# A change to a kernel

A Trainium2 kernel in Tile. Each change is traced through the code before it is run; then its result is given, and at the end why.

## The inputs

From the reference program:

~~~python
D_MODEL = 1024
BATCH = 1
SEQ = 512
DEPTH = 1
HEAD_DIM = 64
N_HEADS = D_MODEL // HEAD_DIM
SWA_Q_HEADS = 3 * N_HEADS // 8
NSA_Q_HEADS = SWA_Q_HEADS
FOX_HEADS = N_HEADS - SWA_Q_HEADS - NSA_Q_HEADS
KV_HEADS = 2
GQA_GROUP = SWA_Q_HEADS // KV_HEADS
Q_BLOCK = 128
SWA_WINDOW = 128
CMP_BLOCK = 32
CMP_STRIDE = 16
SEL_BLOCK = 64
SEL_TOP_N = 8
NSA_WINDOW = 512
SEL_Q_CHUNK = 32
SEL_FORCE = 1.0e4
FORGET_BIAS_INIT = 3.0
N_EXPERTS = 32
TOP_K = 4
D_EXPERT = D_MODEL
SWIGLU_LIMIT = 7.0
SWIGLU_ALPHA = 1.702
MOE_BLOCK = 128
LN_EPS = 1e-5
FOX_W = FOX_HEADS * HEAD_DIM
SWA_QW = SWA_Q_HEADS * HEAD_DIM
NSA_QW = NSA_Q_HEADS * HEAD_DIM
KV_W = KV_HEADS * HEAD_DIM
COL_SIZES = (FOX_W, FOX_W, FOX_W, FOX_HEADS,
             SWA_QW, KV_W, KV_W,
             NSA_QW, KV_W, KV_W, KV_W, KV_W, KV_W, KV_W, 3 * NSA_Q_HEADS)
N_IN_COLS = sum(COL_SIZES)
FOX_F_OFFSET = 3 * FOX_W
kernel_name = "hybrid_fox_swa_nsa_moe_deepnorm"
_drawn_inputs = setup_inputs
def setup_inputs(seed: int = 0) -> dict:
    key = jax.random.key(seed)
    ks = jax.random.split(key, 18)
    beta = (8.0 * DEPTH) ** -0.25
    L, D = DEPTH, D_MODEL
    def nrm(k, shape, scale):
        return scale * jax.random.normal(k, shape, jnp.float32)
    x = nrm(ks[0], (BATCH, SEQ, D), 1.0)
    w_in = nrm(ks[1], (L, D, N_IN_COLS), D ** -0.5)
    b_in = nrm(ks[2], (L, N_IN_COLS), 0.01).at[:, FOX_F_OFFSET:FOX_F_OFFSET + FOX_HEADS].add(FORGET_BIAS_INIT)
    sinks = nrm(ks[3], (L, SWA_Q_HEADS), 0.5)
    cmp_pe = nrm(ks[4], (L, 2, CMP_BLOCK, HEAD_DIM), 0.02)
    cmp_w1 = nrm(ks[5], (L, 2, CMP_BLOCK * HEAD_DIM, HEAD_DIM), (CMP_BLOCK * HEAD_DIM) ** -0.5)
    cmp_w2 = nrm(ks[6], (L, 2, HEAD_DIM, HEAD_DIM), HEAD_DIM ** -0.5)
    w_out = nrm(ks[7], (L, D, D), beta * D ** -0.5)
    ln1_g = 1.0 + nrm(ks[8], (L, D), 0.02)
    ln1_b = nrm(ks[9], (L, D), 0.02)
    router_w = nrm(ks[10], (L, D, N_EXPERTS), D ** -0.5)
    router_b = nrm(ks[11], (L, N_EXPERTS), 0.01)
    w_gate_up = nrm(ks[12], (L, N_EXPERTS, D, 2 * D_EXPERT), D ** -0.5)
    b_gate_up = nrm(ks[13], (L, N_EXPERTS, 2 * D_EXPERT), 0.01)
    w_down = nrm(ks[14], (L, N_EXPERTS, D_EXPERT, D), beta * D_EXPERT ** -0.5)
    b_down = nrm(ks[15], (L, N_EXPERTS, D), 0.01)
    ln2_g = 1.0 + nrm(ks[16], (L, D), 0.02)
    ln2_b = nrm(ks[17], (L, D), 0.02)
    return {"x": x, "w_in": w_in, "b_in": b_in, "sinks": sinks,
            "cmp_pe": cmp_pe, "cmp_w1": cmp_w1, "cmp_w2": cmp_w2, "w_out": w_out,
            "ln1_g": ln1_g, "ln1_b": ln1_b, "router_w": router_w, "router_b": router_b,
            "w_gate_up": w_gate_up, "b_gate_up": b_gate_up, "w_down": w_down,
            "b_down": b_down, "ln2_g": ln2_g, "ln2_b": ln2_b}
def setup_inputs(seed=0):
    import zlib
    import numpy as np
    out = dict(_drawn_inputs(seed))
    spreads = {}
    factors = {'sinks': 4.712,
     'cmp_pe': 8.0,
     'router_b': 3.604,
     'b_gate_up': 8.0,
     'b_down': 8.0,
     'ln2_g': 2.858,
     'ln2_b': 2.874}
    for name, (base, spread) in spreads.items():
        noise = np.random.default_rng([zlib.crc32(name.encode()), seed]).standard_normal(out[name].shape)
        drawn = base * np.exp(spread * noise) if base else spread * noise
        out[name] = jnp.asarray(drawn.astype(out[name].dtype))
    for name, factor in factors.items():
        out[name] = (out[name] * factor).astype(out[name].dtype)
    return out
~~~

## The kernel

This version passes the check below. Parts that the changes do not touch are left out, as marked.

~~~python
from contextlib import ExitStack
import concourse.bass as bass
import concourse.tile as tile
from concourse import mybir
from concourse._compat import with_exitstack
FT = mybir.dt.float32
I32 = mybir.dt.int32
BF = mybir.dt.bfloat16
FR = mybir.dt.float32r
U32 = mybir.dt.uint32
AF = mybir.ActivationFunctionType
OP = mybir.AluOpType
# ... lines 13 to 15 left out
P = 128
S = 512
D = 1024
NT = S // P
HD = 64
NC_CMP = 31
NE = 32
TOPK = 4
SL, NG, NQ = 32, 3, 4
CAP = SL * NG
G = 3 * NE
# ... lines 27 to 46 left out
def layer(ctx, tc, x, w_in, b_in, sinks, cmp_pe, cmp_w1, cmp_w2, w_out, ln1_g, ln1_b,
# ... lines 48 to 52 left out
    consts = ctx.enter_context(tc.tile_pool(name="consts", bufs=1))
    dpool = ctx.enter_context(tc.tile_pool(name="dpool", bufs=1, space=DRAM))
    x1d = dpool.tile([S * NQ, 256], FT, name="x1d")
    accd = dpool.tile([S * NQ, 256], FT, name="accd")
    chunks = []
    order = []
    for e in range(NE + 1):
        if e < NE:
            order += [("gu", e, k) for k in range(8)]
        if e > 0:
            order += [("dn", e - 1, n) for n in range(4)]
    wt = {}
    state = {"next": 0}
    def fetch(pool, pin=False):
        kind, e, k = order[state["next"]]
        t = pool.tile([P, 2, 1024], FT, name="wring", tag="wring")
        if kind == "gu":
# ... lines 70 to 79 left out
    def ring_pool(n):
        p = ctx.enter_context(tc.tile_pool(name=f"ring{len(slots)}", bufs=n, side="left", reuse_waits="tile"))
        slots.extend([p] * n)
    def x1_pool():
        p = ctx.enter_context(tc.tile_pool(name="x1p", bufs=1, side="left", reuse_waits="tile"))
        return (p.tile([P, NT, 1024], FT, name="x1all"), p.tile([G, 2048], BF, name="bpart"),
                p.tile([G, NE], BF, name="bsel"))
# ... lines 87 to 89 left out
    routing, x1all, bpart, bsel = attention(tc, locals())
    moe(ctx, tc, locals())
def attention(tc, env):
# ... lines 93 to 98 left out
    def pool(stack, name, bufs=1, **kw):
        return stack.enter_context(tc.tile_pool(name=name, bufs=bufs, side="right" if stack is right else "left",
# ... lines 101 to 107 left out
    psum = right.enter_context(tc.tile_pool(name="psum", bufs=2, space=PSUM))
    late = ExitStack()
    mix_n = late.enter_context(tc.tile_pool(name="mix_n", bufs=1, side="right", reuse_waits="tile"))
    wp = late.enter_context(tc.tile_pool(name="wp", bufs=3, side="right", reuse_waits="tile"))
    nsa = ExitStack()
    nsap = nsa.enter_context(tc.tile_pool(name="nsap", bufs=1, side="right", reuse_waits="tile"))
    proj = ExitStack()
    xp = proj.enter_context(tc.tile_pool(name="xp", bufs=1, side="left"))
    cmp_ = ExitStack()
    cp = cmp_.enter_context(tc.tile_pool(name="cmp", bufs=1, side="left"))
# ... lines 118 to 128 left out
    def load_piece(segs, k0=0, k1=8):
        n = sum(m for _, m in segs)
        raw = wp.tile([P, 1096], FT, name="raw", tag="raw", bufs=2)
        v = raw[:, :(k1 - k0) * n].rearrange("p (k c) -> p k c", c=n)
        o = 0
        for c0, m in segs:
            nc.sync.dma_start(v[:, :, o:o + m], win[:, k0:k1, c0:c0 + m])
            o += m
        return raw, n, k1 - k0
# ... lines 138 to 198 left out
    def proj_t(c0, row):
# ... lines 200 to 203 left out
        ps = psum.tile([P, S], FT, name="pjt", tag="pj")
        for q in ((0, 256), (256, S)) if row == R_NKC else ((0, S),):
            qs = slice(*q)
            for k in range(8):
                for n_, (a, b) in enumerate(((wh, xh), (wh, xl), (wl, xh))):
                    nc.tensor.matmul(ps[:, qs], a[:, k, :], b[:, k, qs], start=(k == 0 and n_ == 0),
                                     stop=(k == 7 and n_ == 2))
        t = work.tile([P, S], FT, name="q32", tag="q32", bufs=2)
        nc.scalar.activation(t, ps, AF.Identity, bias=bscl[:, row:row + 1], scale=scl[:, row:row + 1])
        return t
    HALF = [slice(0, HD), slice(HD, P)]
    def query_pair(c0, row, dst0, dst1, eng=nc.vector):
        t = proj_t(c0, row)
        for h, d in enumerate((dst0, dst1)):
# ... lines 218 to 220 left out
    def key_pair(c0, row, dst0, dst1, eng=nc.vector):
        t = proj_t(c0, row)
        for h, (dh, dl) in enumerate((dst0, dst1)):
# ... lines 224 to 228 left out
    def proj_v(segs, dst, bias):
        n = sum(m for _, m in segs)
        halves = [split_piece(load_piece(segs, 4 * a, 4 * a + 4)) for a in range(2)]
        for t in range(NT):
            ps = psum.tile([P, S], FT, name="pjv", tag="pj")
            for k in range(8):
                wh, wl = halves[k // 4]
                ts = slice(t * P, (t + 1) * P)
                for n_, (a, b) in enumerate(((xh, wh), (xh, wl), (xl, wh))):
                    nc.tensor.matmul(ps[:, :n], a[:, k, ts], b[:, k % 4, :], start=(k == 0 and n_ == 0),
                                     stop=(k == 7 and n_ == 2))
            nc.vector.tensor_add(dst[:, t, :], ps[:, :n], bias)
# ... lines 241 to 250 left out
    for u, (c0, row) in enumerate(((C_NKC, R_NKC), (C_NVC, R_NVC))):
# ... lines 252 to 254 left out
        w1c.append(w1t)
# ... lines 256 to 260 left out
        xs.append(x2)
# ... lines 262 to 278 left out
    for u in range(2):
        blk = cp.tile([P, 16, 2, NC_CMP], FT, name="blk", tag="c4", bufs=6)
        for h in range(2):
            src = xs[u][:, h]
            wnd = bass.AP(tensor=src.tensor, offset=src.offset, ap=[list(src.ap[0]), [2, 16], [16, NC_CMP]])
            (nc.gpsimd if h else nc.vector).tensor_tensor(blk[:, :, h, :], wnd,
                                                          peT[:, u, :, None].to_broadcast([P, 16, NC_CMP]), op=OP.add)
# ... lines 286 to 327 left out
    for a, m in ((0, 4), (1, 2)):
# ... lines 329 to 334 left out
        cst.append(t)
# ... lines 336 to 347 left out
    nc.vector.tensor_tensor(cmf, cmf, nmc[:, :, None].to_broadcast([P, 24, 32]), op=OP.subtract)
# ... lines 349 to 355 left out
    nc.vector.tensor_tensor(cmf, cmf, dnc.rearrange("p i h -> p (i h)")[:, :, None].to_broadcast([P, 24, 32]),
# ... lines 357 to 367 left out
    def scores(q, ks, i, k0, n, extra=None):
        ps = psum.tile([P, S], FT, name="sc", tag="sc", bufs=3)
        ops = [(q[:, i * P:(i + 1) * P], k[:, k0:k0 + n]) for k in ks] + ([extra] if extra else [])
        for n_, (a, b) in enumerate(ops):
            nc.tensor.matmul(ps[:, :n], a, b, start=(n_ == 0), stop=(n_ == len(ops) - 1))
        return ps
    def soft(ps, n, bias, slope, init, nm, den, pr=None):
        if pr is None:
            pr = work.tile([P, S], FT, name="pr", tag="pr", bufs=6)
        nc.vector.tensor_tensor_reduce(pr[:, :n], ps, bias, slope, init, OP.add, OP.min, nm)
        nc.scalar.activation(pr[:, :n], pr[:, :n], AF.Exp, bias=nm, scale=-1.0, accum_out=den)
        return pr
    def probs_t(pr, n, r, pool=False, more=None):
        if pool:
            nc.gpsimd.tensor_tensor(pr[:, :n], pr[:, :n], r.to_broadcast([P, n]), op=OP.mult)
# ... lines 383 to 387 left out
        if more is not None:
            sb = more.tile([P, S], FT, name="ptn", tag="ptn", bufs=PTN)
# ... lines 390 to 406 left out
    for i in range(NT):
        n = (i + 1) * P
        ot = psum.tile([P, S], FT, name="ot", tag="ot", bufs=1)
        for c in range(3):
# ... lines 411 to 413 left out
            for h in range(2):
                hh = 2 * c + h
                for b in range(2):
                    ps = scores(nq[hh], [k[hh // 3][:, b] for k in (nkh, nkl)], i, 0, n)
                    prs[h][b] = soft(ps[:, :n], n, bn[:, S - n:], NSA_SL[hh], 1e38, nm[:, h, b:b + 1],
# ... lines 419 to 439 left out
    fp = fox.enter_context(tc.tile_pool(name="fox", bufs=1, side="left", reuse_waits="tile"))
# ... lines 441 to 458 left out
    for h in range(4):
        for t in range(NT):
            nc.tensor.matmul(cps[32 * h:32 * (h + 1), t * P:], lf[:, t, h:h + 1].to_broadcast([P, 32]),
# ... lines 462 to 467 left out
    part = fp.tile([P, S], BF, name="cpart")
    dec = fp.tile([P, S], BF, name="dec")
    nc.vector.tensor_copy(part, cr)
    nc.gpsimd.tensor_tensor(cr, cr, part, op=OP.subtract)
    nc.vector.tensor_scalar(dec, part, sel[:, 0:1], None, op0=OP.mult)
    for j in (1, 2):
        part = fp.tile([P, S], BF, name="cpart")
        nc.vector.tensor_copy(part, cr)
        if j == 1:
            nc.gpsimd.tensor_tensor(cr, cr, part, op=OP.subtract)
        nc.vector.scalar_tensor_tensor(dec, part, sel[:, j:j + 1], dec, op0=OP.mult, op1=OP.add)
# ... lines 479 to 485 left out
    mix_fs = mixs.enter_context(tc.tile_pool(name="mix_fs", bufs=1, side="right", reuse_waits="tile"))
    mfh = mix_fs.tile([P, 5, S], FR, name="mfh")
    mfl = mix_fs.tile([P, 5, S], FR, name="mfl")
    for i in range(NT):
        n = (i + 1) * P
        ot = psum.tile([P, S], FT, name="ot", tag="ot", bufs=1)
        for c in range(2):
# ... lines 493 to 495 left out
            for h in range(2):
                hh = 2 * c + h
                r = slice(32 * hh, 32 * (hh + 1))
                ps = scores(fq[hh], fk[hh], i, 0, n, (routing.on[r, :], dec[r, :n]))
                prs.append(soft(ps[:, :n], n, mz[:, S - n:], 1.0, 1e38, nm[:, h:h + 1], den[:, h:h + 1]))
# ... lines 501 to 510 left out
    sp = swa.enter_context(tc.tile_pool(name="swa", bufs=1, side="right", reuse_waits="tile"))
# ... lines 512 to 518 left out
    nc.vector.tensor_scalar(bs, bd, float(P), BIG, op0=OP.is_ge, op1=OP.mult)
# ... lines 520 to 534 left out
    x1all, bpart, bsel = env["x1_pool"]()
    env["ring_pool"](NA[0])
    outq = []
    def load_out(q):
        cs = slice(q * 256, (q + 1) * 256)
        for a in range(2):
# ... lines 541 to 543 left out
            outq.append((raw, 256, 4))
# ... lines 545 to 547 left out
    for j, src in enumerate((env["ln1_g"], env["ln1_b"])):
# ... lines 549 to 554 left out
    for j, src in enumerate((env["ln1_g"], env["ln1_b"])):
        nc.sync.dma_start(gbr[8 * j:8 * j + 8, :], src.rearrange("o (k p) -> (o k) p", p=P))
    for i in range(NT):
        k0 = max(0, i - 1) * P
        n = (i + 1) * P - k0
        ot = psum.tile([P, S], FT, name="ot", tag="ot", bufs=1)
        for c in range(3):
# ... lines 562 to 564 left out
            for h in range(2):
                hh = 2 * c + h
                ps = scores(sq[hh], skt[hh // 3], i, k0, n)
                prs.append(soft(ps[:, :n], n, bs[:, 256 - n:], SWA_SL[hh], nsink[:, hh:hh + 1], nm[:, h:h + 1],
# ... lines 569 to 577 left out
            for j in range(nb):
                for h in range(2):
                    v0 = (2 * c + h) // 3 * HD
                    nc.tensor.matmul(ot[HALF[h], c * P:(c + 1) * P], sv[:, k0 // P + j, v0:v0 + HD],
                                     pts[h][:, j * P:(j + 1) * P], start=(j == 0), stop=(j == nb - 1))
        mix_out(ot, 3, mfh, mfl, 2, i)
    sel = rsm.tile([G, NE], FT, name="esel")
    nc.vector.tensor_reduce(sel, ident[:G, :G].rearrange("p (j e) -> p e j", j=3), AX.X, OP.add)
    nc.vector.tensor_copy(bsel, sel)
    for c in range(4):
# ... lines 588 to 591 left out
        nc.scalar.copy(bpart[:, cs], r[:G, :])
        nc.vector.tensor_tensor(r[:G, :], r[:G, :], bpart[:, cs], op=OP.subtract)
        for j in (1, 2):
            nc.scalar.copy(bpart[j * NE:(j + 1) * NE, cs], r[j * NE:(j + 1) * NE, :])
        j = slice(2 * NE, G)
        nc.vector.tensor_tensor(r[j, :], r[j, :], bpart[j, cs], op=OP.subtract)
        nc.scalar.copy(bpart[j, cs], r[j, :])
# ... lines 599 to 602 left out
    def fold():
# ... lines 604 to 607 left out
        for j in range(2):
            for k in range(8):
                nc.tensor.matmul(rps[:, j * NE:(j + 1) * NE], gbT[:, j, k:k + 1].to_broadcast([P, P]), rw[:, k, :],
# ... lines 611 to 613 left out
        nc.vector.tensor_tensor(rw, rw, gbT[:, 0, :, None].to_broadcast([P, 8, NE]), op=OP.mult)
    x1t = [[None, None] for _ in range(NT)]
    def turn(t, q):
        a, k0 = q // 2, q % 2 * 2
        if k0 == 0:
# ... lines 619 to 624 left out
        nc.scalar.copy(x1t[t][a][:, k0:k0 + 2], pt[:, :256].rearrange("p (k q) -> p k q", k=2))
    def router(t, rs):
# ... lines 627 to 632 left out
        routing.pick(small, work, psum, t, lg)
    NORM = ["pp", "vv", "pp", "vp"]
    def norm(t, mv, rs):
# ... lines 636 to 644 left out
        nc.sync.dma_start(env["x1d"].rearrange("(s c) d -> s (c d)", c=NQ)[t * P:(t + 1) * P, :], x1all[:, t, :])
# ... lines 646 to 650 left out
    def product(q, t, rows, first, last, ps, parts):
        ts = slice(t * P, (t + 1) * P)
        for r in rows:
            mh, ml, c = mix[r]
            wh, wl = parts[r // 4]
            for n_, (a, b) in enumerate(((mh, wh), (mh, wl), (ml, wh))):
                nc.tensor.matmul(ps, a[:, c, ts], b[:, r % 4, :], start=(first and r == rows[0] and n_ == 0),
                                 stop=(last and r == rows[-1] and n_ == 2), skip_group_check=True)
    def residual(q, t, ps):
        cs = slice(q * 256, (q + 1) * 256)
        nc.vector.scalar_tensor_tensor(x1all[:, t, cs], x1all[:, t, cs], ALPHA, ps, op0=OP.mult, op1=OP.add)
        nc.vector.bn_stats(st[:, t, q, :], x1all[:, t, cs])
    for q in range(4):
        parts = [split_piece(outq.pop(0)) for _ in range(2)]
# ... lines 665 to 671 left out
        if q < 3:
            pss = [psum.tile([P, 2, 256], FT, name="op", tag="pj") for _ in range(2)]
            halves = ([5, 6, 7, 4], [0, 1, 2, 3]) if q == 0 else ([4, 5, 6, 7], [0, 1, 2, 3])
            for n_, rows in enumerate(halves):
                for t in range(NT):
                    product(q, t, rows, n_ == 0 and t % 2 == 0, n_ == 1, pss[t // 2][:, t % 2], parts)
# ... lines 678 to 680 left out
        else:
# ... lines 682 to 691 left out
            for t in range(NT):
                ps = psum.tile([P, S], FT, name="op", tag="pj")
                product(q, t, list(range(8)), True, True, ps[:, :256], parts)
                residual(q, t, ps[:, :256])
# ... lines 696 to 706 left out
    return routing, x1all, bpart, bsel
class Routing:
    def __init__(self, tc, pool, dist):
# ... lines 710 to 712 left out
        self.msk = pool.tile([P, NT, NE], BF, name="msk")
        self.pos = pool.tile([P, NE, NT], FT, name="pos")
        self.val = pool.tile([P, NE, NT, 5], BF, name="val")
# ... lines 716 to 721 left out
        self.us = pool.tile([P, P], BF, name="us")
# ... lines 723 to 727 left out
        self.ix0 = pool.tile([P, 1, NG], I32, name="ix0")
        self.gw0 = pool.tile([P, 1, NG], FT, name="gw0")
        self.on = pool.tile([P, P], BF, name="on")
        nc.gpsimd.memset(self.on, 1.0)
        self.slot = pool.tile([P, NG * P], BF, name="slot")
        nc.gpsimd.iota(self.slot, pattern=[[SL, NG], [0, NQ], [1, SL]], base=0, channel_multiplier=0, **kw)
# ... lines 734 to 740 left out
        nc.vector.tensor_scalar(self.cm, self.cm, -float(NQ), None, op0=OP.add)
        self.big = pool.tile([P, 1], FT, name="big")
        nc.vector.tensor_scalar(self.big, pio, float(NQ * S), self.cm, op0=OP.add, op1=OP.subtract)
    def pick(self, small, work, psum, t, lg):
# ... lines 745 to 747 left out
        nc.vector.max(v8, lg)
        nc.vector.max_index(i8, v8, lg)
        idf = small.tile([P, TOPK], FT, name="idf", tag="idf")
        nc.vector.tensor_copy(idf, i8[:, :TOPK])
        oh = small.tile([P, NE, TOPK], FT, name="oh", tag="oh", bufs=2)
        nc.vector.tensor_tensor(oh, self.ie[:, :, None].to_broadcast([P, NE, TOPK]),
                                idf[:, None, :].to_broadcast([P, NE, TOPK]), op=OP.is_equal)
        mf = self.mf[:, t, :]
        nc.vector.tensor_reduce(mf, oh, AX.X, OP.add)
        nc.vector.tensor_copy(msk[:, t, :], mf)
        pp = psum.tile([P, 512], FT, name="pp", tag="sc", bufs=3)
        for u in range(t + 1):
            nc.tensor.matmul(pp[:, :NE], self.us if u == t else self.on, msk[:, u, :], start=(u == 0), stop=(u == t))
        val = self.val[:, :, t, :]
        nc.vector.tensor_scalar(val[:, :, 0], mf, self.tokp, None, op0=OP.mult)
        nc.scalar.activation(val[:, :, 1], mf, AF.Copy, scale=float(512 * t))
        nc.vector.tensor_copy(self.pos[:, :, t], pp[:, :NE])
        if t == 0:
            self.a0 = [work.tile([P, 2, NG * P], BF, name="a0", tag=tag, bufs=bufs) for tag, bufs in (("q32", 2), ("ptsb", 3))]
        self.places(self.a0[t // 2][:, t % 2:t % 2 + 1], self.pos[:, 0, t:t + 1])
        nm = small.tile([P, 1], FT, name="nmx", tag="nmx")
        nc.vector.tensor_scalar(nm, v8[:, 0:1], -1.0, None, op0=OP.mult)
        nc.scalar.activation(self.gd[:, t, :], lg, AF.Exp, bias=nm)
    def gates_of(self, pool, work):
        nc, gd = self.nc, self.gd
        gs = pool.tile([P, NT], FT, name="gs")
        r1 = work.tile([P, NT * NE], FT, name="r1", tag="q32", bufs=2).rearrange("p (t e) -> p t e", t=NT)
        part = [self.val[:, :, :, 2 + j].rearrange("p e t -> p t e") for j in range(3)]
        self.tc.keep_in_program_order(nc.vector.tensor_tensor(gd, gd, self.mf, op=OP.mult))
        nc.vector.tensor_reduce(gs, gd, AX.X, OP.add)
        nc.vector.reciprocal(gs, gs)
        nc.vector.tensor_tensor(gd, gd, gs[:, :, None].to_broadcast([P, NT, NE]), op=OP.mult)
        nc.vector.tensor_copy(part[0], gd)
        nc.vector.tensor_tensor(r1, gd, part[0], op=OP.subtract)
        nc.vector.tensor_copy(part[1], r1)
        nc.vector.tensor_tensor(part[2], r1, part[1], op=OP.subtract)
        self.collect(2, 3)
        nc.vector.tensor_copy(self.v0[:, 0, :, 2:], self.ip[:, :5 * NG].rearrange("p (g v) -> p g v", v=5)[:, :, 2:])
        self.gates(pool, self.v0, 1, self.gw0)
    def places(self, a, pos, pin=False):
        n = pos.shape[1]
        ins = self.nc.vector.tensor_tensor(a, self.slot[:, None, :].to_broadcast([P, n, NG * P]),
                                           pos[:, :, None].to_broadcast([P, n, NG * P]), op=OP.is_equal)
        if pin:
            self.tc.keep_in_program_order(ins)
        return a
    def listed(self, ip, o, a, val, c0=0, n=5):
        for g in range(NG):
            for t in range(NT):
                self.nc.tensor.matmul(ip[:, o + 5 * g + c0:o + 5 * g + c0 + n],
                                      a(t)[:, g * P:(g + 1) * P],
                                      val[:, t, c0:c0 + n], start=(t == 0), stop=(t == NT - 1))
    def collect(self, c0, n):
        self.listed(self.ip, 0, lambda t: self.a0[t // 2][:, t % 2], self.val[:, 0], c0, n)
    def first(self, pool, psum):
        self.ip = psum.tile([P, 512], FT, name="ip0", tag="ot", bufs=1)
        self.v0 = pool.tile([P, 1, NG, 5], FT, name="v0")
        self.collect(0, 2)
        self.nc.vector.tensor_copy(self.v0[:, 0, :, :2],
                                   self.ip[:, :5 * NG].rearrange("p (g v) -> p g v", v=5)[:, :, :2])
        self.rows(pool, self.v0, 1, self.ix0)
    def rows(self, pool, v, n, ix):
        nc = self.nc
        inv = pool.tile([P, n, NG], FT, name="inv", tag="inv")
        nc.vector.tensor_scalar(inv, v[:, :, :, 0], 0.0, self.big, op0=OP.is_equal, op1=OP.mult)
        nc.vector.scalar_tensor_tensor(inv, v[:, :, :, 0], self.cm, inv, op0=OP.add, op1=OP.add)
        nc.vector.tensor_add(ix, inv, v[:, :, :, 1])
    def gates(self, pool, v, n, gw):
        g = pool.tile([P, n, NG], FT, name="gsum", tag="inv")
        self.nc.vector.tensor_add(g, v[:, :, :, 4], v[:, :, :, 3])
        self.nc.vector.tensor_add(gw, g, v[:, :, :, 2])
def moe(ctx, tc, env):
    nc = tc.nc
    ident, routing, x1all = env["ident"], env["routing"], env["x1all"]
    x1d, accd, fetch, order, wt, state = (env[k] for k in ("x1d", "accd", "fetch", "order", "wt", "state"))
    slots, orow, bpart, bsel = env["slots"], env["orow"], env["bpart"], env["bsel"]
    b_gate_up, b_down, dpool = env["b_gate_up"], env["b_down"], env["dpool"]
    rt = ctx.enter_context(tc.tile_pool(name="rt", bufs=1, side="right", reuse_waits="tile"))
    mk = ctx.enter_context(tc.tile_pool(name="mk", bufs=2, side="right", reuse_waits="tile"))
    msm = ctx.enter_context(tc.tile_pool(name="msm", bufs=4, side="right", reuse_waits="tile"))
    psg = ctx.enter_context(tc.tile_pool(name="psg", bufs=1, space=PSUM))
    pst = ctx.enter_context(tc.tile_pool(name="pst", bufs=3, space=PSUM))
    nring = len(slots)
    def fetch_next(pin=False):
        if state["next"] < len(order):
            fetch(slots[state["next"] % nring], pin)
    def loads():
        bd = [mk.tile([P, 6, P], FT, name="bd", tag="at").rearrange("p a b -> p (a b)") for _ in range(2)]
        for hf in range(2):
            for t in range(NT):
                tc.keep_in_program_order(nc.sync.dma_start(bd[hf][t * NE:(t + 1) * NE, :512],
                                                           b_down[0, :, hf * 512:(hf + 1) * 512]))
        return bd
    def start_sum(bd):
        gt = rt.tile([P, P], FT, name="gt")
        gp = pst.tile([P, 512], FT, name="gp", tag="tr")
        nc.tensor.transpose(gp[:, :P], routing.gd.rearrange("p t e -> p (t e)"), ident)
        nc.vector.tensor_copy(gt, gp[:, :P])
        for t in range(NT):
            r = slice(t * NE, (t + 1) * NE)
            for hf in range(2):
                sl = slice(hf * 512, (hf + 1) * 512)
                ps = pst.tile([P, 512], FT, name="ip", tag="tr")
                nc.tensor.matmul(ps, gt[r, :], bd[hf][r, :512], start=True, stop=True)
# ... lines 852 to 857 stand in the diff
        for t in range(NT):
            nc.tensor.matmul(cp[:, :NE], routing.on, routing.msk[:, t, :], start=(t == 0), stop=(t == NT - 1))
        nc.vector.tensor_copy(cnt, cp[:, :NE])
        nbf = rt.tile([P, NE + 1], FT, name="nbf")
        nc.vector.tensor_scalar(nbf[:, :NE], cnt, float(CAP), None, op0=OP.is_gt)
        cge = rt.tile([P, NE], FT, name="cge")
        for b in range(2, -(-S // CAP)):
            nc.vector.tensor_scalar(cge, cnt, float(CAP * b), None, op0=OP.is_gt)
# ... lines 866 to 871 stand in the diff
        n = next((b for b in bases if b > e0), NE) - e0
        ip = pst.tile([P, 512], FT, name="ixp", tag="tr")
        for e in range(n):
            a = mk.tile([P, NT, NG * P], BF, name="places", tag="places")
            routing.places(a, routing.pos[:, e0 + e], pin=e0 == 1)
            routing.listed(ip, e * 5 * NG, lambda t: a[:, t], routing.val[:, e0 + e])
        v = mk.tile([P, n, NG, 5], FT, name="ixv", tag="ixv")
        nc.vector.tensor_copy(v, ip[:, :n * 5 * NG].rearrange("p (e g v) -> p e g v", g=NG, v=5))
        ix = rt.tile([P, n, NG], I32, name="ix", tag="ix", bufs=3)
        gw = rt.tile([P, n, NG], FT, name="gw", tag="gw", bufs=3)
        routing.rows(msm, v, n, ix)
        routing.gates(msm, v, n, gw)
        for e in range(n):
            ixs[e0 + e] = [ix[:, e, g:g + 1] for g in range(NG)]
            gwt[e0 + e] = [gw[:, e, g:g + 1] for g in range(NG)]
    xgb = []
    for i in range(3):
        xb = rt.tile([P, 768], FT, name=f"xg{i}")
        nc.gpsimd.memset(xb, 0.0)
        xgb.append(xb)
    def gather(ix, i):
        xg = xgb[i % 3]
        for g in range(NG):
            nc.gpsimd.indirect_dma_start(out=xg[:, g * 256:(g + 1) * 256], out_offset=None, in_=x1d,
                                         in_offset=bass.IndirectOffsetOnAxis(ap=ix[g], axis=0),
                                         bounds_check=NQ * S - 1, oob_is_err=False)
        return xg
    def transposed(src, tag, bufs):
        dst = mk.tile([P, 6, P], FT, name=tag, tag=tag, bufs=bufs)
        for a, n in ((0, 4), (4, 2)):
            pt = pst.tile([P, 512], FT, name="tp", tag="tr")
            for u in range(n):
                nc.tensor.transpose(pt[:, u * P:(u + 1) * P], src[:, (a + u) * P:(a + u + 1) * P], ident)
            nc.scalar.copy(dst[:, a:a + n], pt[:, :n * P].rearrange("p (u q) -> p u q", q=P))
# ... lines 906 to 922 stand in the diff
        ga = mk.tile([P, 3, 256], FT, name="ga", tag="ga", bufs=1)
        nc.vector.tensor_scalar(ga, v[:, :, :, 0], 7.0, None, op0=OP.min)
        up = mk.tile([P, 3, 256], FT, name="up", tag="up", bufs=1)
        nc.vector.tensor_scalar(up, v[:, :, :, 1], 7.0, -7.0, op0=OP.min, op1=OP.max)
        sg = mk.tile([P, 3, 256], FT, name="sg", tag="sg", bufs=1)
        nc.scalar.activation(sg, ga, AF.Sigmoid, scale=1.702)
# ... lines 929 to 943 stand in the diff
            cs = slice(g * 256, (g + 1) * 256)
            nc.scalar.activation(y[:, cs], ya[:, g, :], AF.Copy, scale=gw[g])
            sc.append(nc.gpsimd.indirect_dma_start(out=accd, out_offset=bass.IndirectOffsetOnAxis(ap=ix[g], axis=0),
                                                   in_=y[:, cs], in_offset=None, bounds_check=NQ * S - 1,
                                                   oob_is_err=False, compute_op=OP.add))
        for a, b in ((0, 1), (0, 2), (1, 2)):
            tc.declare_no_dep(sc[b].ins, sc[a].ins, reason="a token is in an expert's list once")
    def ring(kind, e):
        def get(k):
            w = wt.pop((kind, e, k))
            fetch_next()
            return w
        return get
    xgs = {}
    def begin(e):
        if e in bases:
            plan(e)
        xgs[e] = gather(ixs[e], e)
    begin(0)
    begin(1)
    begin(2)
    for _ in range(MORE):
        fetch_next()
    nc.sync.dma_start(dpool.tile([1, 8], FT, name="markd"), xgs[0][0:1, 0:8])
    for _ in range(2):
        fetch_next(True)
    start = loads()
    while state["next"] < nring:
        fetch_next(True)
    hid = act(gate_up(transposed(xgs.pop(0), "xt", 1), ring("gu", 0), bsel[:, 0:1]))
# ... lines 974 to 995 stand in the diff
    nmax = -(-S // CAP) - 1
# ... lines 997 to 1006 stand in the diff
                                skip_runtime_bounds_check_because=why)
            with tc.For_i(0, nb):
                nc.vector.tensor_scalar(col, col, -float(CAP), None, op0=OP.add)
                ip = pst.tile([P, 512], FT, name="ixp", tag="tr")
# ... lines 1011 to 1020 stand in the diff
                def stream(src, view):
                    def get(k):
                        t = wm[k % 4]
                        nc.sync.dma_start(t, view(src, k))
                        return t
                    return get
                def gu_view(w, k):
                    return w[0, bass.ds(e, 1), k * P:(k + 1) * P, :].rearrange("o p (a c) -> (o p) a c", a=2)
                def dn_view(w, k):
                    return w[0, bass.ds(e, 1), k * 256:(k + 1) * 256, :].rearrange("o (a p) c -> p (o a) c", p=P)
                xg = gather(ixg, 0)
                hm = act(gate_up(transposed(xg, "xt", 1), stream(w_gate_up, gu_view), pick))
                down(transposed(hm, "at", 2), stream(w_down, dn_view), ixg, [gw[:, 0, g:g + 1] for g in range(NG)])
    av = accd.rearrange("(s c) d -> s (c d)", c=NQ)
    for t in range(NT):
        nc.sync.dma_start(x1all[:, t, :], av[t * P:(t + 1) * P, :])
    norms = []
    for t in range(NT):
        x1 = x1all[:, t, :]
        mv = msm.tile([P, 2], FT, name="mv", tag="mv")
        st = msm.tile([P, 2, 6], FT, name="bnst", tag="bnst")
        for a in range(2):
            nc.vector.bn_stats(st[:, a, :], x1[:, a * 512:(a + 1) * 512])
        nc.vector.bn_aggr(mv, st)
        rs = msm.tile([P, 2], FT, name="rs", tag="rs")
        nc.vector.tensor_scalar(rs[:, 0:1], mv[:, 1:2], EPS, None, op0=OP.add)
        nc.gpsimd.tensor_tensor(rs[:, 0:1], rs[:, 0:1], routing.mhalf, op=OP.pow)
        if "v" * 2 != NORM2[t]:
            nc.vector.scalar_tensor_tensor(rs[:, 1:2], mv[:, 0:1], -1.0, rs[:, 0:1], op0=OP.mult, op1=OP.mult)
        norms.append((mv, rs))
    for t, (mv, rs) in enumerate(norms):
        for a in range(2):
            cs = slice(a * 512, (a + 1) * 512)
            v = x1all[:, t, cs]
            if NORM2[t][a] == "v":
                nc.vector.scalar_tensor_tensor(v, v, mv[:, 0:1], g2[:, cs], op0=OP.subtract, op1=OP.mult)
                nc.vector.scalar_tensor_tensor(v, v, rs[:, 0:1], b2[:, cs], op0=OP.mult, op1=OP.add)
            else:
                nc.scalar.activation(v, v, AF.Identity, bias=rs[:, 1:2], scale=rs[:, 0:1])
                (nc.vector if NORM2[t][a] == "m" else nc.gpsimd).tensor_tensor(v, v, g2[:, cs], op=OP.mult)
                nc.gpsimd.tensor_tensor(v, v, b2[:, cs], op=OP.add)
            nc.sync.dma_start(orow[t * P:(t + 1) * P, cs], v)
_INS = ['x', 'w_in', 'b_in', 'sinks', 'cmp_pe', 'cmp_w1', 'cmp_w2', 'w_out', 'ln1_g', 'ln1_b', 'router_w',
        'router_b', 'w_gate_up', 'b_gate_up', 'w_down', 'b_down', 'ln2_g', 'ln2_b']
_OUTS = [((1, 512, 1024), 'float32')]
def kernel(**inputs):
    import numpy as _np
    import concourse.bacc as _bacc
    import concourse.tile as _tile
    from concourse import mybir as _mybir
    from concourse.bass_utils import run_bass_kernel_spmd as _run
    nc = _bacc.Bacc("TRN2", target_bir_lowering=False, num_devices=1)
    arrays, args = {}, []
    for name in _INS:
        a = _np.ascontiguousarray(inputs[name])
        arrays[f"in_{name}_dram"] = a
        args.append(nc.dram_tensor(f"in_{name}_dram", a.shape, _mybir.dt.from_np(a.dtype), kind="ExternalInput").ap())
    for i, (shape, dtype) in enumerate(_OUTS):
        dt = _mybir.dt.from_np(_np.dtype(dtype))
        args.append(nc.dram_tensor(f"out_{i}_dram", shape, dt, kind="ExternalOutput").ap())
    with _tile.TileContext(nc) as tc:
        layer(tc, *args)
    r = _run(nc, [arrays], core_ids=[0])
    return r.results[0]["out_0_dram"]
~~~

## The check

Each version is built for the chip and then run in the instruction-level simulator with its race detector on. The run must end, and the outputs must be finite and agree with the reference within bounds. A version can fail by a data race, a semaphore race, a deadlock, NaN or inf, wrong values, a read of memory that it has not written, or a refusal by the build. The simulator fills memory that was never written with NaN and refuses most reads of bytes that still belong to an earlier tile. Tile gives a tile its slot at its first write; tiles of one tag take their slots in the order in which the code first writes them, while other ready work may be reordered; a deadlock over slots is found when the kernel is built.

## Change 1, to the kernel above

~~~diff
--- before.py
+++ after.py
@@ -852,6 +852,7 @@
                 nc.vector.scalar_tensor_tensor(x1all[:, t, sl], x1all[:, t, sl], ALPHA, ps, op0=OP.mult, op1=OP.add)
             nc.sync.dma_start(accd.rearrange("(s c) d -> s (c d)", c=NQ)[t * P:(t + 1) * P, :], x1all[:, t, :])
     nbi = rt.tile([P, NE + 1], I32, name="nbi")
+    thr = rt.tile([P, NE], I32, name="thr")
     def count():
         cnt = rt.tile([P, NE], FT, name="cnt")
         cp = pst.tile([P, 512], FT, name="cp", tag="tr")
@@ -866,6 +867,7 @@
             nc.vector.tensor_add(nbf[:, :NE], nbf[:, :NE], cge)
         nc.vector.tensor_reduce(nbf[:, NE:], nbf[:, :NE], AX.X, OP.max)
         nc.vector.tensor_copy(nbi, nbf)
+        nc.vector.tensor_scalar(thr, cnt, float(2 * SL), None, op0=OP.is_gt)
     bases = [1] + list(range(2, NE, 2))
     ixs, gwt = ({0: [v[:, 0, g:g + 1] for g in range(NG)]} for v in (routing.ix0, routing.gw0))
     def plan(e0):
@@ -906,17 +908,39 @@
         return dst
     def listed(xt, k, g):
         return xt[:, 2 * g + k % 2, SL * (k // 2):SL * (k // 2 + 1)]
-    def gate_up(xt, weights, pick):
+    def third(e):
+        return nc.values_load(thr[0:1, e:e + 1], engines=[mybir.EngineType.PE], min_val=0, max_val=1,
+                              skip_runtime_bounds_check_because="the result of a comparison")
+    def groups(more, full, part):
+        full()
+        if more is None:
+            part()
+        else:
+            with tc.If(more > 0):
+                part()
+    def gate_up(xt, weights, pick, more=None):
         ps = psg.tile([P, NG, 512], FT, name="gu", tag="gu")
-        def column_tiles(lhs, w, start, stop):
-            for g in range(NG):
+        def column_tiles(lhs, w, start, stop, gs):
+            for g in gs:
                 for c in range(NQ):
                     nc.tensor.matmul(ps[SL * c:SL * (c + 1), g, :], lhs(g), w[:, c * 512:(c + 1) * 512], start=start,
                                      stop=stop)
-        column_tiles(lambda g: pick.to_broadcast([G, SL]), bpart, True, False)
-        for k in range(8):
-            w = weights(k).rearrange("p a c -> p (a c)")
-            column_tiles(lambda g: listed(xt, k, g), w, False, k == 7)
+        def rows(ws, k0, gs):
+            if k0 == 0:
+                column_tiles(lambda g: pick.to_broadcast([G, SL]), bpart, True, False, gs)
+            for k, w in enumerate(ws, k0):
+                column_tiles(lambda g: listed(xt, k, g), w, False, k == 7, gs)
+        for k in range(0, 8, 2):
+            ws = []
+            def full():
+                for u in range(2):
+                    ws.append(weights(k + u).rearrange("p a c -> p (a c)"))
+                    rows_u(u)
+            def rows_u(u):
+                rows([ws[u]], k + u, range(2))
+            def part():
+                rows(ws, k, range(2, NG))
+            groups(more, full, part)
         return ps
     def act(ps):
         v = ps.rearrange("p g (f u) -> p g f u", u=2)
@@ -929,15 +953,18 @@
         nc.vector.tensor_mul(ga, ga, sg)
         nc.vector.scalar_tensor_tensor(ga, up, 1.0, ga, op0=OP.add, op1=OP.mult)
         return ga.rearrange("p g f -> p (g f)")
-    def down(at, weights, ix, gw):
+    def down(at, weights, ix, gw, more=None):
         ya = psg.tile([P, NQ, 256], FT, name="ya", tag="ya")
-        for k in range(8):
-            if k % 2 == 0:
-                w = weights(k // 2)
-            for g in range(NG):
-                for c in range(NQ):
-                    nc.tensor.matmul(ya[SL * c:SL * (c + 1), g, :], listed(at, k, g), w[:, k % 2, c * 256:(c + 1) * 256],
-                                     start=(k == 0 and g % 2 == 0), stop=(k == 7), skip_group_check=True)
+        def rows(w, k0, gs):
+            for k in (k0, k0 + 1):
+                for g in gs:
+                    for c in range(NQ):
+                        nc.tensor.matmul(ya[SL * c:SL * (c + 1), g, :], listed(at, k, g),
+                                         w[:, k % 2, c * 256:(c + 1) * 256], start=(k == 0 and g % 2 == 0),
+                                         stop=(k == 7), skip_group_check=True)
+        for k in range(0, 8, 2):
+            w = weights(k // 2)
+            groups(more, lambda: rows(w, k, range(2)), lambda: rows(w, k, range(2, NG)))
         y = mk.tile([P, 768], FT, name="y", tag="y", bufs=1)
         sc = []
         for g in range(NG):
@@ -974,22 +1001,24 @@
     start_sum(start)
     count()
     xt = transposed(xgs.pop(1), "xt", 1)
+    more = {}
     for e in range(1, NE + 1):
         at = transposed(hid, "at", 2)
         if e < NE:
             if e + 2 < NE:
                 begin(e + 2)
-            ps = gate_up(xt, ring("gu", e), bsel[:, e:e + 1])
+            more[e] = third(e)
+            ps = gate_up(xt, ring("gu", e), bsel[:, e:e + 1], more[e])
             if e + 1 < NE:
                 xt = transposed(xgs.pop(e + 1), "xt", 1)
-        down(at, ring("dn", e - 1), ixs[e - 1], gwt[e - 1])
+        down(at, ring("dn", e - 1), ixs[e - 1], gwt[e - 1], more.pop(e - 1, None))
         if e < NE:
             hid = act(ps)
     gb = slots[0].tile([P, 2, D], FT, name="gb2", tag="wring")
     for j, src in enumerate((env["ln2_g"], env["ln2_b"])):
         tc.keep_in_program_order(nc.sync.dma_start(gb[:, j], dram_ap(src, 0, [[0, P], [1, D]])))
     g2, b2 = gb[:, 0], gb[:, 1]
-    more = ctx.enter_context(tc.tile_pool(name="more", bufs=2))
+    extra = ctx.enter_context(tc.tile_pool(name="more", bufs=2))
     w_gate_up, w_down = env["w_gate_up"], env["w_down"]
     wm = [slots[-1].tile([P, 2, 1024], FT, name=f"wm{k}", tag="wring") for k in range(4)]
     why = "a count of blocks, at most ceil(S / CAP)"
@@ -997,10 +1026,10 @@
     some = nc.values_load(nbi[0:1, NE:NE + 1], min_val=0, max_val=nmax, skip_runtime_bounds_check_because=why)
     with tc.If(some > 0):
         with tc.For_i(0, NE) as e:
-            pick = more.tile([G, 1], BF, name="pick", bufs=1)
+            pick = extra.tile([G, 1], BF, name="pick", bufs=1)
             nc.vector.tensor_copy(pick, bsel[:, bass.ds(e, 1)])
-            col = more.tile([P, NT], FT, name="col", bufs=1)
-            cval = more.tile([P, NT, 5], BF, name="cval", bufs=1)
+            col = extra.tile([P, NT], FT, name="col", bufs=1)
+            cval = extra.tile([P, NT, 5], BF, name="cval", bufs=1)
             nc.vector.tensor_copy(col[:, None, :], routing.pos[:, bass.ds(e, 1), :])
             nc.vector.tensor_copy(cval[:, None], routing.val[:, bass.ds(e, 1), :, :])
             nb = nc.values_load(nbi[0:1, bass.ds(e, 1)], min_val=0, max_val=nmax,
@@ -1011,10 +1040,10 @@
                 a = mk.tile([P, NT, NG * P], BF, name="places", tag="places")
                 routing.places(a, col)
                 routing.listed(ip, 0, lambda t: a[:, t], cval)
-                v = more.tile([P, 1, NG, 5], FT, name="vm", bufs=1)
+                v = extra.tile([P, 1, NG, 5], FT, name="vm", bufs=1)
                 nc.vector.tensor_copy(v, ip[:, :5 * NG].rearrange("p (e g v) -> p e g v", g=NG, v=5))
-                ix = more.tile([P, 1, NG], I32, name="ixm", bufs=1)
-                gw = more.tile([P, 1, NG], FT, name="gwm", bufs=1)
+                ix = extra.tile([P, 1, NG], I32, name="ixm", bufs=1)
+                gw = extra.tile([P, 1, NG], FT, name="gwm", bufs=1)
                 routing.rows(msm, v, 1, ix)
                 routing.gates(msm, v, 1, gw)
                 ixg = [ix[:, 0, g:g + 1] for g in range(NG)]
~~~

### Trace

1. The hunks, in order.
- Hunk 1 adds `thr`, `[P, NE]` I32 in pool `rt` (128 bytes per partition).
- Hunk 2 adds a VectorE `tensor_scalar` in `count()` that writes `thr` as `cnt > 64`.
- Hunk 3 adds `third(e)`, a register load on PE only, and `groups`, which puts `part()` under `tc.If(more > 0)`. `gate_up` now runs k in pairs. Groups 0 and 1 of PSUM tile `gu` are unconditional and group 2 is conditional.
- Hunk 4 splits `down` the same way over PSUM tile `ya`.
- Hunk 5 passes `more[e]` to `gate_up` and `down`, and renames pool variable `more` to `extra`.
- Hunks 6 and 7 carry the rename through.

2. Is `thr` written before it is read? `count()` is called before the loop, and `third(1)` is the first load. `cnt` comes from `matmul(cp[:, :NE], routing.on, routing.msk[:, t, :])` summed over 4 tiles, so partition 0 holds each expert's token count. The output is SBUF, 4-byte, written by VectorE from an fp32 input, with values 0 or 1. Write precedes read.

3. Banks of `gu`. The shape `[P, 3, 512]` fp32 gives 2 KiB per g, so g is bank g of the tile. Column tile c writes quadrant c. With k=0: `full` runs `rows([w0], 0, range(2))`, which issues the bias matmuls with start=True and then k=0. Next is `rows([w1], 1, ...)`. `part` runs `rows(ws, 0, [2])`, which issues bias, k=0 and k=1. With k=6, `enumerate(ws, 6)` gives 6 and 7, and stop falls on 7. The closures run inside their own trip, so `k` and `ws` are current. Each bank and quadrant gets exactly one start. When taken, the sums equal the old ones.

4. Banks of `ya`. The shape `[P, 4, 256]` fp32 gives 1 KiB per g. Groups 0 and 1 share the first bank and g=2 opens the second. `start=(k == 0 and g % 2 == 0)` fires for g=0 and g=2. The Trainium skill, "PSUM — Partial Sum Buffer", states that a first matmul clears the bits of its own bank and quadrants only. So g=1 overwrites on cleared bits at k=0, and moving g=2 later disturbs neither. The flags hold.

5. Is the branch ever skipped? There are 512 × 4 = 2048 assignments over 32 experts, a mean of 64, and the threshold is `float(2 * SL)` = 64. The counts sum to 2048, so not all 32 can exceed 64. About half of experts 1 to 31 are expected at 64 or below and skip g=2. Expert 0 always runs in full: its `gate_up` has `more=None` and `more.pop(0, None)` gives None.

6. What is read after a skip in `gate_up`? Each call makes a new tile: `ps = psg.tile([P, NG, 512], FT, name="gu", tag="gu")`, in a pool with bufs=1. `act` reads all three groups without a condition: `tensor_scalar(ga, v[:, :, :, 0], 7.0, None, op0=OP.min)` and the same for `up`, over `[P, 3, 256]`. The only writers of `ps[:, 2, :]` are the matmuls in `part()`. For a skipped expert e, no instruction writes bank 2 under tile e. Its bytes were last written under the `gu` tile of an earlier expert, at the latest-run one that took the branch or expert 0. The check refuses most reads of bytes that still belong to an earlier tile. The first skipped expert's `act` makes that read.

7. The same in `down`. `activation(y[:, cs], ya[:, g, :], AF.Copy, scale=gw[g])` runs for g in `range(NG)`. For a skipped expert, `ya[:, 2, :]` still holds an earlier `ya` tile's data. In loop order, `act(ps)` of expert e closes trip e and `down` of expert e comes in trip e+1, dependent on it. The read in step 6 is therefore met first.

8. Would the stale values reach the output, if the read were allowed? They are finite, since expert 0 wrote both regions. With a count of 64 or less, slots 64 to 95 are empty. `rows` then adds `self.big` where `v[:, :, :, 0]` equals 0, `gw` is 0, and the scatter has `bounds_check=NQ * S - 1, oob_is_err=False`. The rows are dropped, so NaN and wrong values are not the failure. This does not make the read legal.

9. Slots across the `If`. The block is scheduled as a unit, and `part()` allocates nothing: `ps`, `xt`, `ws` and `w` all exist before it. Weight tiles of a pair now stay live until `part` ends, so two ring slots are held rather than one. `get(k)` pops chunk n and fetches chunk n + nring, which needs the slot of chunk n. That fetch waits on `part`, and `part` does not need the fetched chunk. The next `full` needs chunks n+2 and n+3, fetched earlier when nring is at least 3 or so. The value of `nring` is in lines left out. A cycle could arise if the scheduler put a waiting fetch ahead of an `If` that the fetch's queue must join. The printed lines do not show that.

10. The branch itself. The condition register exists on PE only, and the body holds only matmuls, so the engine that branches holds the value. There are 8 `If` blocks for each of 31 experts, 248 in all. `more[e]` lives from trip e to `down` in trip e+1, so two values are live at once. The `gate_up` matmuls carry no `skip_group_check`, and bank 2's group now starts in one `If` block and stops in another, four blocks later in k order. Whether the builder accepts such a group, or a PE-only condition, the Trainium skill does not say. Semaphores around the blocks are Tile's, and none is written by hand.

11. The overflow loop. Its `gate_up` and `down` calls pass no `more`, so `part()` runs unconditionally and every bank is written. Every printed use of the pool now reads `extra`, and the dict `more` is not used as a pool. New SBUF is 128 bytes per partition, and PSUM use is unchanged.

12. Weighing. A build refusal or slot deadlock from steps 9 and 10 would come earlier in time, but both rest on behaviour that is not printed. The read in step 6 follows from the printed lines and the counts of step 5, on every schedule. The forecast is that the run stops at `act` of the first expert from 1 upward with at most 64 tokens, when VectorE reads `ps[:, 2, :]` while those bytes belong to an earlier `gu` tile.

Verdict before the run: it reads memory that it has not written, or goes out of bounds (chance of passing: 12 in 100).

### Result

The version read memory that it had not written, or went out of bounds.

~~~text
RuntimeError: Attempt to read data for psum tensor gu_5169 (id: 317) accessed memory that's potentially conflicting with
  - gu_4836 (line 922, id: 310)
~~~

## Trying a fix

Step 6 found this fault: `gu_5169` is the skipped expert's tile, read by `act`, and `gu_4836`, allocated at line 922, still owns group 2's bytes. Step 7 gives the same slip in `ya`. An unconditional write of group 2 is needed in both; zeros keep the skip and suit the readers.

~~~diff
--- before.py
+++ after.py
@@ -921,4 +921,6 @@
     def gate_up(xt, weights, pick, more=None):
         ps = psg.tile([P, NG, 512], FT, name="gu", tag="gu")
+        if more is not None:
+            nc.vector.memset(ps[:, 2, :], 0.0)
         def column_tiles(lhs, w, start, stop, gs):
             for g in gs:
@@ -956,4 +958,6 @@
     def down(at, weights, ix, gw, more=None):
         ya = psg.tile([P, NQ, 256], FT, name="ya", tag="ya")
+        if more is not None:
+            nc.vector.memset(ya[:, 2, :], 0.0)
         def rows(w, k0, gs):
             for k in (k0, k0 + 1):
~~~

Each new tile owns group 2's bytes before the branch. A skip gives zero activations and a zero product; a taken branch starts with `start=True` and overwrites the zeros. The 62 memsets lie in banks that groups 0 and 1 do not use, and no space is added. What remains is the order of VectorE's write against the conditional PE block, and faults in the 248 branches or the weight ring that the first stop hid. A pass is more likely than not. Chance of passing: 74 in 100.

The patched version passed the check.

The pass confirms that group 2 may be skipped once both tiles hold zeros; the patched version was not run on a chip. The patch removes what the check refuses: every reader meets bytes of its own tile. By the printed code it only quiets the check, since the group 2 rows of a skipped expert are dropped before they reach the output with or without the zeros. Part of its price is that group 2's matmuls, where they run, must wait for a VectorE write. No run tested the `ya` hunk alone. "An unconditional write of group 2 is needed in both" is too strong: conditional readers could also serve.

## Why change 1 failed

The deciding rule comes from the check's description: most reads of bytes that still belong to an earlier tile are refused. Before the change, `for g in range(NG)` wrote every group of the new tile on each call, so `act` and the copy out of `ya` never met such bytes.

By the code, only the checker objects (chip not run). For an empty slot, `rows` gives `pio + NQ * S`, with `pio` likely the partition index. That is past `bounds_check=NQ * S - 1`, so the scatter drops those rows.

The trace in hindsight. Step 6 decided it, with the counts of step 5. Step 7 put the `gu` read before the `ya` read.

Step 10 is false in "four blocks later in k order". The group starts in the k=0 block and stops in the k=6 block, three blocks later.

The first result settles the build doubts of steps 9 and 10: the build accepted the PE-only condition and the group split across `If` blocks, and it found no slot deadlock. The patched version then ran to the end with them.

Step 8 rested on left-out definitions (`tokp`, `pio`, `cm`), and step 9 on the left-out ring size.

To carry over. When a change puts some writes of a tile under `tc.If`, list every unconditional reader of that region and check whether the tile is allocated afresh on each call. If it is, and no other instruction writes the region, a skipped branch leaves the reader on bytes that its tile never wrote. Where they still belong to an earlier tile, the check refuses most such reads, even when the values are later discarded.
